# Rescheduling of the first projection's statistics and transposes, of the PSUM pool used for the Q/K transposes, and of the dense work interleaved with attention

A Trainium2 kernel in Tile, reviewed for correctness before it was run.

## The reference

~~~python
import jax, jax.numpy as jnp
from jax import lax
import numpy as np
D_MODEL = 1024
BATCH = 1
SEQ = 1024
DEPTH = 1
GRID_W = 64
NA_WIDTH = D_MODEL // 2
NA_HEADS = 8
NA_HEAD_DIM = NA_WIDTH // NA_HEADS
WIN_ROWS_MAX = 8
WIN_COLS = 16
POOL_WIDTH = D_MODEL - NA_WIDTH
POOL_WINDOWS = (2, 4, 8, 16)
POOL_GROUPS = len(POOL_WINDOWS)
POOL_GROUP_DIM = POOL_WIDTH // POOL_GROUPS
MIX_WIDTH = NA_WIDTH + POOL_WIDTH
IN_WIDTH = 3 * NA_WIDTH + POOL_WIDTH
D_FF = -(-8 * D_MODEL // (3 * 256)) * 256
EPS = 1e-6
kernel_name = "hybrid_neighbourhood_attn_multiscale_pool_block"
def rms_norm(x, g):
    xf = x.astype(jnp.float32)
    y = xf * lax.rsqrt(jnp.mean(xf * xf, axis=-1, keepdims=True) + EPS)
    return (y * g.astype(jnp.float32)).astype(x.dtype)
def neighbourhood_attention(q, k, v, rpb):
    B, T, H, Dh = q.shape
    rows = T // GRID_W
    wr = min(WIN_ROWS_MAX, rows)
    q = q.reshape(B, rows, GRID_W, H, Dh)
    k = k.reshape(B, rows, GRID_W, H, Dh)
    v = v.reshape(B, rows, GRID_W, H, Dh)
    row_start = jnp.clip(jnp.arange(rows) - wr // 2, 0, rows - wr)
    cols = jnp.arange(GRID_W)
    col_idx = jnp.clip(cols - WIN_COLS // 2, 0, GRID_W - WIN_COLS)[:, None] + jnp.arange(WIN_COLS)
    col_rel = col_idx - cols[:, None] + (WIN_COLS - 1)
    rpb_cols = rpb.astype(jnp.float32)[:, :, col_rel]
    scale = Dh ** -0.5
    def one_row(r):
        rs = row_start[r]
        kb = lax.dynamic_slice_in_dim(k, rs, wr, axis=1)
        vb = lax.dynamic_slice_in_dim(v, rs, wr, axis=1)
        kg = kb[:, :, col_idx]
        vg = vb[:, :, col_idx]
        qr = lax.dynamic_index_in_dim(q, r, axis=1, keepdims=False)
        row_rel = rs + jnp.arange(wr) - r + (WIN_ROWS_MAX - 1)
        bias = jnp.transpose(rpb_cols[:, row_rel], (0, 2, 1, 3))
        s = jnp.einsum('bqhd,bwqkhd->bhqwk', qr, kg,
                       preferred_element_type=jnp.float32) * scale + bias[None]
        p = jax.nn.softmax(s.reshape(B, H, GRID_W, wr * WIN_COLS), axis=-1)
        p = p.reshape(B, H, GRID_W, wr, WIN_COLS).astype(v.dtype)
        return jnp.einsum('bhqwk,bwqkhd->bqhd', p, vg)
    out = lax.map(one_row, jnp.arange(rows))
    return jnp.moveaxis(out, 0, 1).reshape(B, T, H * Dh)
def multiscale_pool(u, w_pool, pool_scale):
    B, T, C = u.shape
    uf = u.astype(jnp.float32)
    csum = jnp.concatenate([jnp.zeros((B, 1, C), jnp.float32), jnp.cumsum(uf, axis=1)], axis=1)
    t = jnp.arange(T)
    outs = []
    for g, w in enumerate(POOL_WINDOWS):
        sl = slice(g * POOL_GROUP_DIM, (g + 1) * POOL_GROUP_DIM)
        lo = jnp.clip(t - w // 2, 0, T)
        hi = jnp.clip(t + w // 2, 0, T)
        cg = csum[:, :, sl]
        mean = (cg[:, hi] - cg[:, lo]) / (hi - lo).astype(jnp.float32)[:, None]
        outs.append(mean - uf[:, :, sl])
    d = jnp.stack(outs, axis=2).astype(u.dtype)
    y = jnp.einsum('btgc,gcd->btgd', d, w_pool).reshape(B, T, C)
    return y * pool_scale
def setup_inputs(seed: int = 0) -> dict:
    key = jax.random.key(seed)
    ks = jax.random.split(key, 14)
    f32 = jnp.float32
    nrm = lambda k, shape, fan_in: jax.random.normal(k, shape, f32) * fan_in ** -0.5
    gain = lambda k, shape: 1.0 + 0.02 * jax.random.normal(k, shape, f32)
    return {
        "x": jax.random.normal(ks[0], (BATCH, SEQ, D_MODEL), f32),
        "norm1_g": gain(ks[1], (DEPTH, D_MODEL)),
        "w_in": nrm(ks[2], (DEPTH, D_MODEL, IN_WIDTH), D_MODEL),
        "q_norm_g": gain(ks[3], (DEPTH, NA_HEAD_DIM)),
        "k_norm_g": gain(ks[4], (DEPTH, NA_HEAD_DIM)),
        "rpb": 0.1 * jax.random.normal(ks[5], (DEPTH, NA_HEADS, 2 * WIN_ROWS_MAX - 1, 2 * WIN_COLS - 1), f32),
        "w_pool": nrm(ks[6], (DEPTH, POOL_GROUPS, POOL_GROUP_DIM, POOL_GROUP_DIM), POOL_GROUP_DIM),
        "pool_scale": gain(ks[7], (DEPTH, POOL_WIDTH)),
        "w_out": nrm(ks[8], (DEPTH, MIX_WIDTH, D_MODEL), MIX_WIDTH),
        "norm2_g": gain(ks[9], (DEPTH, D_MODEL)),
        "w_gate": nrm(ks[10], (DEPTH, D_MODEL, D_FF), D_MODEL),
        "w_up": nrm(ks[11], (DEPTH, D_MODEL, D_FF), D_MODEL),
        "w_down": nrm(ks[12], (DEPTH, D_FF, D_MODEL), D_FF),
    }
def reference(x, norm1_g, w_in, q_norm_g, k_norm_g, rpb, w_pool, pool_scale, w_out,
              norm2_g, w_gate, w_up, w_down):
    B, T, _ = x.shape
    for l in range(DEPTH):
        h = rms_norm(x, norm1_g[l])
        proj = h @ w_in[l]
        q = proj[..., :NA_WIDTH].reshape(B, T, NA_HEADS, NA_HEAD_DIM)
        k = proj[..., NA_WIDTH:2 * NA_WIDTH].reshape(B, T, NA_HEADS, NA_HEAD_DIM)
        v = proj[..., 2 * NA_WIDTH:3 * NA_WIDTH].reshape(B, T, NA_HEADS, NA_HEAD_DIM)
        u = proj[..., 3 * NA_WIDTH:]
        q = rms_norm(q, q_norm_g[l])
        k = rms_norm(k, k_norm_g[l])
        a = neighbourhood_attention(q, k, v, rpb[l])
        p = multiscale_pool(u, w_pool[l], pool_scale[l])
        x = x + jnp.concatenate([a, p], axis=-1) @ w_out[l]
        h2 = rms_norm(x, norm2_g[l])
        x = x + (jax.nn.silu(h2 @ w_gate[l]) * (h2 @ w_up[l])) @ w_down[l]
    return x
_drawn_inputs = setup_inputs
def setup_inputs(seed=0):
    import zlib
    import numpy as np
    out = dict(_drawn_inputs(seed))
    spreads = {}
    factors = {'norm1_g': 4.401,
     'q_norm_g': 8.0,
     'k_norm_g': 8.0,
     'rpb': 17.868,
     'pool_scale': 4.978,
     'norm2_g': 12.57}
    for name, (base, spread) in spreads.items():
        noise = np.random.default_rng([zlib.crc32(name.encode()), seed]).standard_normal(out[name].shape)
        drawn = base * np.exp(spread * noise) if base else spread * noise
        out[name] = __import__('jax').numpy.asarray(drawn.astype(out[name].dtype))
    for name, factor in factors.items():
        out[name] = (out[name] * factor).astype(out[name].dtype)
    return out
~~~

## The kernel before

This version passed the check below.

Parts that the change does not touch are left out, as marked.

~~~python
from contextlib import ExitStack
from functools import partial
import concourse.bass as bass
import concourse.tile as tile
from concourse import mybir
from concourse._compat import with_exitstack
from concourse.masks import make_identity
F32 = mybir.dt.float32
F32R = mybir.dt.float32r
AF = mybir.ActivationFunctionType
ALU = mybir.AluOpType
AX = mybir.AxisListType
PSUM = bass.MemoryType.PSUM
P = 128
DM = 1024
T = 1024
KC = DM // P
NT = T // P
NPAIR = 4
HD = 64
DFF = 2816
NFC = DFF // P
EPS = 1e-6
NEG = -1.0e30
BIG = 3.0e38
CG0 = [0, 1, 3, 4]
COLPAT = [0, 1, 1, 2]
RQ = [[0, 1], [0, 1, 2], [1, 2, 3], [2, 3]]
KE = 2
W0 = 42
KSS = 6
WARM = 17
CYC = [3, 3, 3, 4, 4, 4, 4, 4, 4, 4, 4, 5, 5, 5, 4, 4]
R0 = 22
FIRST = [3, 3, 4, 4, 4, 4, 4, 4, 4, 4, 4]
CYC3 = CYC
WCYC = [1] + [2] * 10 + [3]
POOL_W = [2, 4, 8, 16]
DGROUPS = [3, 4, 4]
NPF = NFC // 2
EARLY = 4
RING = 10
SLOTS = 45
LEADP = 3
@with_exitstack
def hybrid_block(ctx, tc, xT, xt, w1, wu, rpbx, wpool, wout, wgu, wd, g2, sm, out):
    nc = tc.nc
    cp = ctx.enter_context(tc.tile_pool(name="cp", bufs=1))
    dp = ctx.enter_context(tc.tile_pool(name="dp", bufs=1, space=bass.MemoryType.DRAM))
    yd = [dp.tile([P, T], F32, name=f"yd_{g}") for g in range(4)]
    sp = ctx.enter_context(tc.tile_pool(name="sp", bufs=SLOTS))
    tq_ = ExitStack()
    tq = tq_.enter_context(tc.tile_pool(name="tq", bufs=3))
    mmp = ctx.enter_context(tc.tile_pool(name="mmp", bufs=3, space=PSUM))
    stp = ctx.enter_context(tc.tile_pool(name="stp", bufs=4, space=PSUM))
    pop = ctx.enter_context(tc.tile_pool(name="pop", bufs=1, space=PSUM))
    def slot(dt, name, shape=None):
        return sp.tile(shape or [P, 1024], dt, tag="t4", name=name)
    def touch(a):
        nc.gpsimd.memset(a.bitcast(F32)[:, 0:1], 0.0)
    def bank(pool, name):
        return pool.tile([P, 512], F32, tag="b", name=name)
    sm_sb = cp.tile([P, 14], F32, name="sm_sb")
    g1_sb, psc_sb, gqk = sm_sb[:, 0:8], sm_sb[:, 8:12], sm_sb[:, 12:14]
    qscale = cp.tile([P, 1], F32, name="qscale")
    ident = cp.tile([P, P], F32, name="ident")
    make_identity(nc, ident)
    vx = cp.tile([P, NT], F32, name="vx")
    evx = cp.tile([P, NT], F32, name="evx")
    rstd = cp.tile([P, NT], F32, name="rstd")
# ... lines 71 to 79 left out
    def rsqrt(pool, y, v, n, nm):
        a = pool.tile([P, max(n, 16)], F32, name=f"rsq_{nm}", tag=f"rsq{n}")[:, :n]
        keep(nc.scalar.activation(a, v, AF.Ln))
        keep(nc.scalar.activation(y, a, AF.Exp, scale=-0.5))
        keepd(nc.vector.tensor_tensor(out=a, in0=y, in1=y, op=ALU.mult))
        keepd(nc.vector.scalar_tensor_tensor(out=a, in0=a, scalar=-0.5, in1=v, op0=ALU.mult, op1=ALU.mult))
        keepd(nc.vector.scalar_tensor_tensor(out=y, in0=a, scalar=1.5, in1=y, op0=ALU.add, op1=ALU.mult))
    def keep(i):
        if pin_act:
            tc.keep_in_program_order(i)
    def keepd(i):
        if pin_dve:
            tc.keep_in_program_order(i)
    def split(h, l, src):
        keep(nc.scalar.copy(h, src))
        keepd(nc.vector.tensor_tensor(out=l, in0=src, in1=h.bitcast(F32), op=ALU.subtract))
    raws = {}
    def fetch(key, src, shape, mk=None):
        name = "raw_" + "_".join(str(i) for i in key)
        raws[key] = mk(name) if mk else slot(F32, name, shape)
        nc.sync.dma_start(out=raws[key], in_=src)
    def cook(key, h, l):
        split(h, l, raws.pop(key))
    def mm3(ps, lh, ll, rh, rl, start, stop):
        mm(ps, lh, rh, start=start, stop=False)
# ... lines 105 to 119 left out
    def cook_w1_(p, kk):
# ... lines 121 to 125 left out
        if p == kk == 0:
            raw = raws.pop(("w1", 0, 0))
            yield
            split(hs[:, 0], ls[:, 0], raw[:, 0])
            yield
            split(hs[:, 1], ls[:, 1], raw[:, 1])
        else:
            cook(("w1", p, kk), hs, ls)
    def cook_w1(p, kk):
        for _ in cook_w1_(p, kk):
            pass
    def cook_x_(k):
        raw = raws.pop(("x", k))
        h = slot(F32R, f"xh_{k}")
        l = slot(F32R, f"xl_{k}")
        n = 512 if k == 0 else T
        for c in range(0, T, n):
            cs = slice(c, c + n)
            keep(nc.scalar.activation(h[:, cs], raw[:, cs], AF.Copy, scale=g1_sb[:, k : k + 1]))
            nc.vector.scalar_tensor_tensor(
                out=l[:, cs],
                in0=raw[:, cs],
                scalar=g1_sb[:, k : k + 1],
                in1=h[:, cs].bitcast(F32),
                op0=ALU.mult,
                op1=ALU.subtract,
            )
            yield
        xh.append(h)
        xl.append(l)
    def cook_x(k):
        for _ in cook_x_(k):
            pass
    kT, qT, vn, vs = {}, {}, {}, {}
    def proj_mm(p, t, ps, k):
        mm3(
            ps[:, :384],
# ... lines 163 to 166 left out
            k == 0,
            k == KC - 1,
        )
    def proj_pass(p, t, ps, k, i):
        ts_ = slice(t * P, t * P + P)
        mm(
            ps[:, :384],
            (xl if i == 2 else xh)[k][:, ts_],
            (wp_l if i == 1 else wp_h)[p, k],
            start=k == 0 and i == 0,
            stop=k == KC - 1 and i == 2,
        )
    def proj_alloc(p):
        qh = slot(F32R, f"qh_{p}")
        ql = slot(F32R, f"ql_{p}")
        kh = slot(F32R, f"kh_{p}")
        kl = slot(F32R, f"kl_{p}")
        vnh = slot(F32R, f"vnh_{p}", [P, NT, P])
        vnl = slot(F32R, f"vnl_{p}", [P, NT, P])
        kT[p], qT[p], vn[p] = (kh, kl), (qh, ql), (vnh, vnl)
        for a in (qh, ql, kh, kl, vnh[:, 0], vnl[:, 0]):
            touch(a)
    qks = {}
    y8s = {}
    def proj_stats(p, tt, pss, mid=None):
        v8 = tq.tile([P, 8], F32, name=f"v8_{p}_{tt}", tag="v8")
        y8 = tq.tile([P, 8], F32, name=f"y8_{p}_{tt}", tag="y8")
        y8s[p, tt] = y8
        for i, ps in enumerate(pss):
            t = 2 * tt + i
            sq = tq.tile([P, 256], F32, name=f"sq_{p}_{t}", tag="sq", bufs=2)
            keep(nc.scalar.activation(sq, ps[:, :256], AF.Square))
            s4 = tq.tile([P, 4], F32, name=f"s4_{p}_{t}", tag="s4")
            keepd(
                nc.vector.tensor_reduce(
                    out=s4, in_=sq.rearrange("p (h d) -> p h d", d=HD), axis=AX.X, op=ALU.add
                )
            )
            keepd(
                nc.vector.tensor_scalar(
                    out=v8[:, 4 * i : 4 * i + 4],
                    in0=s4,
                    scalar1=1.0 / HD,
                    scalar2=evx[:, t : t + 1],
                    op0=ALU.mult,
                    op1=ALU.add,
                )
            )
        if mid:
            mid(p, 2 * tt, pss)
        rsqrt(tq, y8, v8, 8, f"q{p}_{tt}")
    def new_qn(p, t):
        return tq.tile([P, 256], F32, name=f"qn_{p}_{t}", tag="qn", bufs=5)
    def take(p, t, ps):
        qn = new_qn(p, t)
        nc.scalar.copy(qn, ps[:, :256])
        proj_vals(p, t, [ps])
        return qn
    def proj_norm(p, tt, pss):
        y8 = y8s.pop((p, tt))
        qk = []
        for i, ps in enumerate(pss):
            qn = new_qn(p, 2 * tt + i) if p == 0 else ps
            keepd(
                nc.vector.tensor_tensor(
                    out=qn.rearrange("p (h d) -> p h d", d=HD),
                    in0=ps[:, :256].rearrange("p (h d) -> p h d", d=HD),
                    in1=y8[:, 4 * i : 4 * i + 4].unsqueeze(2).to_broadcast([P, 4, HD]),
                    op=ALU.mult,
                )
            )
            qk.append(qn)
        qks[p, tt] = qk
    def proj_vals(p, t0, pss):
        vnh, vnl = vn[p]
        for t, ps in enumerate(pss, t0):
            keep(nc.scalar.activation(vnh[:, t, :], ps[:, 256:384], AF.Copy, scale=rstd[:, t : t + 1]))
            keepd(
                nc.vector.scalar_tensor_tensor(
                    out=vnl[:, t, :],
                    in0=ps[:, 256:384],
                    scalar=rstd[:, t : t + 1],
                    in1=vnh[:, t, :].bitcast(F32),
                    op0=ALU.mult,
                    op1=ALU.subtract,
                )
            )
    def proj_evac_a(p, tt, pss):
        proj_stats(p, tt, pss)
        proj_norm(p, tt, pss)
    def proj_evac_b(p, tt, pool=stp):
        (kh, kl), (qh, ql) = kT[p], qT[p]
        qk = qks.pop((p, tt))
        pt = bank(pool, f"qkt_{p}_{tt}")
        for s in range(2):
            for i in range(2):
                tr(
                    pt[:, s * 256 + i * P : s * 256 + i * P + P], qk[i][:, s * P : s * P + P], ident
                )
        c = slice(tt * 256, tt * 256 + 256)
        qo = [a.rearrange("p (h b q i) -> p h q b i", h=2, b=4, q=2)[:, tt // 2, tt % 2] for a in (qh, ql)]
        qi = pt[:, 0:256].rearrange("p (b i) -> p b i", b=4)
        keep(nc.scalar.activation(qo[0], qi, AF.Copy, scale=qscale))
        keepd(
            nc.vector.scalar_tensor_tensor(
                out=qo[1], in0=qi, scalar=qscale, in1=qo[0].bitcast(F32), op0=ALU.mult, op1=ALU.subtract
            )
        )
        split(kh[:, c], kl[:, c], pt[:, 256:512])
    def proj_shift(p):
        vs[p] = tuple(slot(F32R, f"vs{n}_{p}", [P, 2, 4, P]) for n in "hl")
        for nat, sh in zip(vn[p], vs[p]):
            n4 = nat.bitcast(F32).rearrange("p (r c) n -> p r c n", c=2)
            s4 = sh.bitcast(F32)
            nc.sync.dma_start(out=s4[0:96, 0], in_=n4[32:128, :, 0, :])
            nc.sync.dma_start(out=s4[96:128, 0], in_=n4[0:32, :, 1, :])
            nc.sync.dma_start(out=s4[0:32, 1], in_=n4[96:128, :, 0, :])
            nc.sync.dma_start(out=s4[32:128, 1], in_=n4[0:96, :, 1, :])
    mixf = {}
    wps = []
    def u_pool(up, hook):
        ones = up.tile([P, P], F32, name="ones", bufs=1)
        nc.gpsimd.memset(ones, 1.0)
        edge = up.tile([P, 4, 16], F32, name="edge", bufs=1)
        for g, w in enumerate(POOL_W):
            h = w // 2
            for t in range(h):
# ... lines 294 to 297 left out
        for half in range(2):
            ps = bank(stp, f"rb_{half}")
            dg = up.tile([P, 4, P], F32, name=f"dg_{half}", tag="dg", bufs=1)
            for i in range(4):
                t = 4 * half + i
                nc.vector.tensor_scalar(
                    out=dg[:, i], in0=ident, scalar1=rstd[:, t : t + 1], scalar2=None, op0=ALU.mult
                )
            mm(ps, ones, dg.rearrange("p i n -> p (i n)"), start=True, stop=True)
            nc.vector.tensor_copy(rb[:, half * 512 : half * 512 + 512], ps)
        us = {}
        def u_mm(g):
            wh, wl = wus[g]
            u = up.tile([P, T + 32], F32, name=f"u_{g}", tag="u")
            us[g] = u
            nc.gpsimd.memset(u[:, 0:16], 0.0)
            nc.gpsimd.memset(u[:, T + 16 : T + 32], 0.0)
            uv = u[:, 16 : 16 + T].rearrange("p (r k c e) -> p r c k e", r=4, k=4, c=8)
            rv = rb.rearrange("p (r c k e) -> p r c k e", r=4, c=8, k=4)
            for half in range(2):
                ps = bank(mmp, f"pu_{g}_{half}")
                hs = slice(half * 512, half * 512 + 512)
                for k in range(KC):
                    mm3(ps, wh[:, k], wl[:, k], xh[k][:, hs], xl[k][:, hs], k == 0, k == KC - 1)
                pv = ps.rearrange("p (r c k e) -> p r c k e", r=2, c=8, k=4)
                for i in range(2):
                    R = 2 * half + i
                    nc.vector.tensor_tensor(out=uv[:, R], in0=pv[:, i], in1=rv[:, R], op=ALU.mult)
                if g == half == 0:
                    hook()
        def u_win(g):
            u = us[g]
            w = POOL_W[g]
            hw = w // 2
            cur = u
            step = 1
            while step < w:
                nx = up.tile([P, T + 32], F32, name=f"pw_{g}_{step}", tag="pw")
                m = step // 2
                lo, hi = (1, T + 32) if step == 1 else (step, T + 32 - step)
                if step == 1:
                    a, c = cur[:, 0 : T + 31], cur[:, 1 : T + 32]
                else:
                    a, c = cur[:, lo - m : hi - m], cur[:, lo + m : hi + m]
                nc.vector.tensor_tensor(out=nx[:, lo:hi], in0=a, in1=c, op=ALU.add)
                cur = nx
                step *= 2
            o = 16
            nc.vector.tensor_tensor(
                out=cur[:, o : o + hw], in0=cur[:, o : o + hw], in1=edge[:, g, 0:hw], op=ALU.mult
            )
            if hw > 1:
                e0 = o + T - hw + 1
                nc.vector.tensor_tensor(
                    out=cur[:, e0 : e0 + hw - 1],
                    in0=cur[:, e0 : e0 + hw - 1],
                    in1=edge[:, g, 9 : 8 + hw],
                    op=ALU.mult,
                )
            d = slot(F32, f"d_{g}")
            dh = slot(F32R, f"dh_{g}")
            dl = slot(F32R, f"dl_{g}")
            nc.vector.scalar_tensor_tensor(
                out=d, in0=cur[:, o : o + T], scalar=1.0 / w, in1=u[:, o : o + T], op0=ALU.mult, op1=ALU.subtract
            )
            split(dh, dl, d)
            y = slot(F32, f"y_{g}")
            yv = y.rearrange("p (r c k e) -> p r k c e", r=4, c=8, k=4)
            wph, wpl = wps[0][:, g], wps[1][:, g]
            for half in range(2):
                ps = bank((stp, pop)[half], f"py_{g}_{half}")
                hs = slice(half * 512, half * 512 + 512)
                mm3(ps, wph, wpl, dh[:, hs], dl[:, hs], True, True)
                pv = ps.rearrange("p (r k c e) -> p r k c e", r=2, k=4, c=8)
                for i in range(2):
                    nc.scalar.activation(
                        yv[:, 2 * half + i], pv[:, i], AF.Copy, scale=psc_sb[:, g : g + 1]
                    )
            nc.sync.dma_start(out=yd[g], in_=y)
        for g in range(4):
# ... lines 378 to 380 left out
            if g < 3:
                cook_wu(g + 1)
            u_mm(g)
            if g:
                u_win(g - 1)
                cook_w1(1, g - 1)
        cook_w1(1, 3)
        return u_win
    wus = {}
    def fetch_wu(g):
        fetch(("wu", g), wu[g], [P, KC, P])
    def cook_wu(g):
        wus[g] = (slot(F32R, f"wuh_{g}", [P, KC, P]), slot(F32R, f"wul_{g}", [P, KC, P]))
        cook(("wu", g), *wus[g])
    su = ExitStack()
    up = su.enter_context(tc.tile_pool(name="up", bufs=2))
    fetch_first()
    warm = slot(F32R, "warm", [P, 256])
    nc.vector.memset(warm.bitcast(F32), 0.0)
    ps = bank(stp, "warm_ps")
    for _ in range(WARM):
        mm(ps[:, :256], warm[:, :P], warm, start=True, stop=True)
    for i in range(4):
# ... lines 404 to 406 left out
        fetch(("x", 2 * i + 1), xT[2 * i + 1], [P, T])
    for t in range(NT):
        fetch(("xt", t), xt[t], None)
    fetch_wu(0)
    fetch(("wp",), wpool, [P, 4, P])
    pin_act = True
    for i in range(4):
        if i:
            cook_w1(0, i)
            cook_x(2 * i)
        else:
            g = cook_w1_(0, 0)
            next(g)
            for _ in cook_x_(0):
                next(g, None)
        cook_x(2 * i + 1)
    ssx = cp.tile([P, NT], F32, name="ssx")
    for t in range(NT):
        raw = raws.pop(("xt", t))
        keep(nc.scalar.activation(raw, raw, AF.Square, accum_out=ssx[:, t : t + 1]))
    pin_act = False
    fetch_wu(1)
    proj_alloc(0)
    cook_wu(0)
    pj = [bank(pl, f"pj_0_{t}") for t, pl in enumerate((mmp, mmp, mmp, stp, stp, pop, stp, stp))]
    pin = True
    for k in range(KC):
        ts = range(8 if k < KE else 6)
        for h in ((0, 1, 2),) if k > 1 else ((0, 1), (2,)) if k else ((0,), (1,), (2,)):
            for t in ts:
                for i in h:
                    proj_pass(0, t, pj[t], k, i)
        if k == KSS:
            nc.vector.tensor_scalar(
                out=vx, in0=ssx, scalar1=1.0 / DM, scalar2=EPS, op0=ALU.mult, op1=ALU.add
            )
            nc.vector.tensor_scalar(out=evx, in0=vx, scalar1=EPS, scalar2=None, op0=ALU.mult)
            rsqrt(tq, rstd, vx, NT, "x")
            nc.vector.scalar_tensor_tensor(
                out=qscale, in0=gqk[:, 0:1], scalar=-(HD**-0.5), in1=gqk[:, 1:2], op0=ALU.mult, op1=ALU.mult
            )
    pin_act = pin_dve = True
    def pair(tt):
        pss = pj[2 * tt : 2 * tt + 2]
        proj_stats(0, tt, pss, proj_vals)
        proj_norm(0, tt, pss)
    def turn(tt):
        proj_evac_b(0, tt, (mmp, mmp, pop, stp)[tt])
    pair(0)
    pair(1)
    for k in range(KE, KC):
        proj_mm(0, 6, pj[6], k)
    turn(0)
    pair(2)
    for k in range(KE, KC):
        if k == 5:
            turn(1)
        proj_mm(0, 7, pj[7], k)
    turn(2)
    pair(3)
    pin = pin_act = pin_dve = False
    wp_hl = slot(F32R, "wp_hl", [P, 2, 4, P])
    wps += [wp_hl[:, 0], wp_hl[:, 1]]
    cook(("wp",), *wps)
    u_win = u_pool(up, lambda: turn(3))
    def attn_alloc(p):
        mf = slot(F32, f"mixf_{p}")
        mixf[p] = mf
        touch(mf)
        proj_shift(p)
    nbs = {}
    def load_bias(p, b):
        for H in range(2):
            if b == 2:
                nbs[p, 2, H] = nbs[p, 1, H]
                continue
            nb = ap.tile([P, 2, 384], F32, name=f"nb_{p}_{b}_{H}", tag="nb", bufs=4)
            nc.sync.dma_start(out=nb, in_=rpbx[p, COLPAT[b], :, H])
            nc.gpsimd.tensor_scalar(out=nb, in0=nb, scalar1=-1.0, scalar2=1.0, op0=ALU.mult, op1=ALU.mult)
            nbs[p, b, H] = nb
    blocks = [(p, b) for p in range(NPAIR) for b in range(4)]
    es = {}
    HH = [(H, j) for H in range(2) for j in range(2)]
    def scores(p, b):
        kv = [a.rearrange("p (r n) -> p r n", n=256) for a in kT[p]]
        qv = [a.rearrange("p (h b n) -> p h b n", h=2, b=4) for a in qT[p]]
        c0 = CG0[b] * 32
        pss = {(H, j): bank(stp, f"s_{p}_{b}_{H}_{j}") for H, j in HH}
        for H in range(2):
            for n, (x, y) in enumerate(((0, 0), (0, 1), (1, 0))):
                for j in range(2):
                    js = slice(64 * j, 64 * j + 64)
                    mm(
                        pss[H, j][:, :384],
                        qv[x][js, H, b],
                        kv[y][js, H : H + 3, c0 : c0 + P],
# ... lines 503 to 506 left out
        for H in range(2):
            sm = tp.tile([P, 2], F32, name=f"sm_{p}_{b}_{H}", tag="sm")
            r = tp.tile([P, 2], F32, name=f"r_{p}_{b}_{H}", tag="r")
            for j in range(2):
                e[H, j] = tp.tile([P, 384], F32, name=f"e_{p}_{b}_{H}_{j}", tag="e", bufs=8)
                m = tp.tile([P, 1], F32, name=f"m_{p}_{b}_{H}_{j}", tag="m", bufs=4)
                nc.vector.tensor_tensor_reduce(
                    out=e[H, j],
                    in0=pss[H, j][:, :384],
                    in1=nbs[p, b, H][:, j],
                    scale=1.0,
                    scalar=BIG,
                    op0=ALU.add,
                    op1=ALU.min,
                    accum_out=m,
                )
                nc.scalar.activation(
                    e[H, j], e[H, j], AF.Exp, bias=m, scale=-1.0, accum_out=sm[:, j : j + 1]
                )
            nc.vector.reciprocal(r, sm)
            for j in range(2):
                a = e[H, j]
                def norm(out, in0, s1):
                    nc.gpsimd.tensor_scalar(
                        out=out, in0=in0, scalar1=s1, scalar2=1.0, op0=ALU.mult, op1=ALU.mult
                    )
                rj = r[:, j : j + 1]
                if H == 0:
                    norm(a, a, rj)
                else:
                    norm(e[0, j][0:64, 256:384], a[0:64, 0:128], rj[0:64])
                    norm(a[:, 128:384], a[:, 128:384], rj)
    def transposes(p, b):
        e = es.pop((p, b))
        pts = [bank(stp, f"pt_{p}_{b}_{j}") for j in range(3)]
        for j in range(2):
            for i in range(5):
                src = e[0, j][:, i * P : i * P + P] if i < 3 else e[1, j][:, (i - 2) * P : (i - 1) * P]
                tr(pts[2][:, j * P : j * P + P] if i == 4 else pts[j][:, i * P : i * P + P], src, ident)
        for j in range(2):
            split(pthl[0][:, j, 0:512], pthl[1][:, j, 0:512], pts[j])
# ... lines 548 to 550 left out
    def values(p, b):
        po = bank(pop, f"po_{p}_{b}")
        pv = po.rearrange("p (j n) -> p j n", j=2)
        for R in range(4):
# ... lines 555 to 557 left out
            if b == 0 or b == 3:
                vh, vl = (a[:, 2 * R + (b == 3), :] for a in vn[p])
            else:
                vh, vl = (a[:, b - 1, R, :] for a in vs[p])
            ph, pl = (a[:, :, base : base + nq] for a in pthl)
            mm(dst, vh, ph, start=R == 0, stop=False, skip_group_check=True)
            mm(dst, vh, pl, start=False, stop=False, skip_group_check=True)
            mm(dst, vl, ph, start=False, stop=R == 3, skip_group_check=True)
        mv = mixf[p].rearrange("p (q b i) -> p q b i", q=4, b=4)
        for j in range(2):
            pr = slice(64 * j, 64 * j + 64)
            nc.scalar.copy(mv[pr, :, b, :], pv[pr, j].rearrange("p (q i) -> p q i", q=4))
    def step(v, more):
        if v < len(blocks):
            if v % 4 == 0:
                attn_alloc(v // 4)
            scores(*blocks[v])
            if v + 1 < len(blocks):
                load_bias(*blocks[v + 1])
        if 1 < v <= len(blocks):
            values(*blocks[v - 2])
        more(4 * v)
        more(4 * v + 1)
        if 0 < v <= len(blocks):
            transposes(*blocks[v - 1])
        more(4 * v + 2)
        more(4 * v + 3)
    late = []
    def flush():
        while late:
            proj_evac_b(late.pop(), 3)
    def g_proj(p):
        proj_alloc(p)
        last = p + 1 == NPAIR
        qns = {}
        def finish(t, ps):
            qns[t] = take(p, t, ps)
            if t % 2:
                proj_evac_a(p, t // 2, [qns.pop(t - 1), qns.pop(t)])
                if t > 1:
                    proj_evac_b(p, t // 2 - 1)
        def together(ts, hook):
            pss = [bank(mmp, f"pj_{p}_{t}") for t in ts]
            for kk in range(4):
                for t, ps in zip(ts, pss):
                    for k in (2 * kk, 2 * kk + 1):
                        proj_mm(p, t, ps, k)
                        yield
                hook(kk)
            for t, ps in zip(ts, pss):
                finish(t, ps)
        yield from together((0, 1), lambda kk: flush() if kk == 2 else None)
        for t in range(2, NT - 3 * last):
            ps = bank(mmp, f"pj_{p}_{t}")
            for k in range(KC):
                proj_mm(p, t, ps, k)
                yield
            finish(t, ps)
            if last:
                if t == 2:
                    for g in range(4):
                        mixf[4 + g] = slot(F32, f"yr_{g}")
                        nc.sync.dma_start(out=mixf[4 + g], in_=yd[g])
            else:
                if t == 5:
                    fetch_w1(p + 1, 0)
                if t == 6:
                    cook_w1(p + 1, 0)
        if last:
            yield from together((5, 6, 7), first_wo)
        late.append(p)
        if p + 1 < NPAIR:
            for i in range(1, 4):
                fetch_w1(p + 1, i)
                cook_w1(p + 1, i)
    mix = {}
    def alloc_mix(cs, hfs=(0, 1)):
        if len(cs) == 2:
            for hf in hfs:
                for nm in range(2):
                    s_ = slot(F32R, f"mx_{cs[0]}_{hf}_{nm}", [P, 2, 512])
                    for i, c in enumerate(cs):
                        mix[c, hf, nm] = s_[:, i]
        else:
            for nm in range(2):
                s_ = slot(F32R, f"mx_{cs[0]}_{nm}")
                for hf in range(2):
                    mix[cs[0], hf, nm] = s_[:, 512 * hf : 512 * hf + 512]
    def split_mix(c, hf, eh=nc.scalar, el=nc.gpsimd):
        src = mixf[c][:, 512 * hf : 512 * hf + 512]
        h, l = mix[c, hf, 0], mix[c, hf, 1]
        if eh is nc.scalar:
            eh.copy(h, src)
        else:
            eh.tensor_copy(h, src)
        el.tensor_tensor(out=l, in0=src, in1=h.bitcast(F32), op=ALU.subtract)
    def first_mix(cs):
        alloc_mix(cs, (0,))
        split_mix(cs[0], 0, nc.gpsimd, nc.vector)
        split_mix(cs[1], 0, nc.scalar, nc.vector)
    def first_wo(kk):
        if kk == 0:
            fetch_wo(2, 0)
# ... lines 661 to 674 left out
    def cook_wo(c2, nh):
        ts_ = [slot(F32R, f"wo_{c2}_{nh}_{nm}", [P, 2, 512]) for nm in range(2)]
        raw = raws.pop(("wo", c2, nh))
        for i in range(2):
            split(ts_[0][:, i], ts_[1][:, i], raw[:, i])
        for i in range(2):
            for nm in range(2):
                wo[2 * c2 + i, nh, nm] = ts_[nm][:, i]
    def w_out(t, nh, cs, n):
        ps = bank(stp if n else mmp, f"pw_{t}_{nh}_{n}")
        ns = slice(nh * 512, nh * 512 + 512)
        ts_ = slice(t % 4 * P, t % 4 * P + P)
        hf = t // 4
        for i, c in enumerate(cs):
            mm3(
                ps,
# ... lines 691 to 696 left out
            )
            yield
        nc.vector.tensor_tensor(out=x2[t][:, ns], in0=ps, in1=x2[t][:, ns], op=ALU.add)
    six = (4, 5, 6, 7, 0, 1)
    eight = six + (2, 3)
    x2 = []
    def g_dense():
        for p in range(1, 4):
            yield from g_proj(p)
        for cs in ((4, 5), (6, 7), (0, 1)):
            alloc_mix(cs, (1,))
        x2.extend(slot(F32, f"x2_{t}") for t in range(4))
        for t in range(4):
            nc.sync.dma_start(out=x2[t], in_=xt[t])
        yield "wo"
        for c2 in (2, 3):
            fetch_wo(c2, 1)
        gs = [w_out(t, 0, six, 0) for t in range(3)]
        for i in range(len(six)):
            for g in gs:
                next(g)
                yield
        for g in gs:
            next(g, None)
        yield from w_out(3, 0, six, 0)
        cook_wo(2, 1)
        fetch_wo(0, 1)
# ... lines 724 to 728 left out
        for t in range(4):
            for i, _ in enumerate(w_out(t, 1, six, 0)):
                if i % 3 == 2 and t < 3:
                    split_mix(six[2 * t + i // 3], 1, nc.scalar, (nc.gpsimd, nc.vector)[i // 3])
                yield
            x2.append(slot(F32, f"x2_{4 + t}"))
            nc.sync.dma_start(out=x2[4 + t], in_=xt[4 + t])
            if t == 1:
# ... lines 737 to 742 left out
        for t in (4, 5):
            gs[t - 4] = w_out(t, 0, eight, 0)
            for _ in six:
                next(gs[t - 4])
                yield
        tail.extend(gs[:2])
    tail = []
# ... lines 750 to 756 left out
    run(R0)
    u_win(3)
    su.close()
    sa = ExitStack()
    ap = sa.enter_context(tc.tile_pool(name="ap", bufs=1))
    tp = sa.enter_context(tc.tile_pool(name="tp", bufs=3))
    pthl = [ap.tile([P, 2, 640], F32R, name=f"pt_{h}") for h in "hl"]
    load_bias(0, 0)
    def more(u):
        if u < 11:
            run(FIRST[u])
        elif u < 43:
            run((CYC if u < 27 else CYC3)[(u - 11) % 16])
        elif u == 43:
            run(1000)
        elif u > W0:
            run(WCYC[min(u - W0 - 1, len(WCYC) - 1)])
    for v in range(len(blocks) + 1):
        if v % 4 == 3:
            flush()
        step(v, more)
    run(1000)
    values(*blocks[-1])
    pin = False
    sa.close()
    alloc_mix((3,))
    for hf in range(2):
        split_mix(3, hf)
    for t in range(4):
        for nh in range(2):
            for _ in w_out(t, nh, (2, 3), 1):
                pass
    for g in tail:
        for _ in g:
            pass
    tq_.close()
    sm2 = ctx.enter_context(tc.tile_pool(name="sm2", bufs=3))
    rg = ctx.enter_context(tc.tile_pool(name="rg", bufs=RING))
    x2d = [dp.tile([P, DM], F32, name=f"x2d_{t}") for t in range(NT)]
    gsd = [dp.tile([7, P, 512], F32, name=f"gsd_{f}") for f in range(NPF)]
    g2b = slot(F32, "g2b")
    nc.sync.dma_start(out=g2b, in_=g2.to_broadcast([P, DM]))
    junk = slot(F32, "junk")
    banks2 = (mmp, mmp, pop)
    nbk = 0
    ACTO = {}
    h2 = {}
    def act_op(o):
        ACTO[o] = [
            [slot(F32R, f"b{o}_{q}_{nm}", [P, 2, 512]) for nm in "hl"] for q in range(2)
        ]
    def turn_op(o, tt, srcs):
        nonlocal nbk
        ts_ = slice(tt % 2 * 256, tt % 2 * 256 + 256)
        for q in range(2):
            pt = bank(banks2[nbk % 3], f"ht_{o}_{tt}_{q}")
            nbk += 1
            for s in range(2):
                for i in range(2):
                    k = 2 * q + s
                    tr(
                        pt[:, s * 256 + i * P : s * 256 + i * P + P], srcs[i][:, k * P : k * P + P], ident
                    )
            hi, lo = ACTO[o][q]
            split(hi[:, :, ts_], lo[:, :, ts_], pt.rearrange("p (s n) -> p s n", s=2))
    def norm2(tt):
        v = sm2.tile([P, 16], F32, name=f"v2_{tt}", tag="v2")[:, :2]
        y = sm2.tile([P, 16], F32, name=f"y2_{tt}", tag="y2")[:, :2]
        for i in range(2):
            t = 2 * tt + i
            ss = sm2.tile([P, 16], F32, name=f"s2_{t}", tag="s2")[:, :1]
            nc.scalar.dma_start(out=x2d[t], in_=x2[t])
            nc.scalar.activation(junk, x2[t], AF.Square, accum_out=ss)
            nc.vector.tensor_scalar(
                out=v[:, i : i + 1], in0=ss, scalar1=1.0 / DM, scalar2=EPS, op0=ALU.mult, op1=ALU.add
            )
        rsqrt(sm2, y, v, 2, f"h{tt}")
        for i in range(2):
            t = 2 * tt + i
            h2[t] = x2[t]
            nc.vector.scalar_tensor_tensor(
                out=h2[t], in0=x2[t], scalar=y[:, i : i + 1], in1=g2b, op0=ALU.mult, op1=ALU.mult
            )
        if tt < 2:
# ... lines 841 to 845 left out
        for i in range(2):
            t = 2 * tt + i
            a, b_ = h2.pop(t - 4), h2.pop(t)
            a0, a1, b0, b1 = a[:, :512], a[:, 512:], b_[:, :512], b_[:, 512:]
            nc.vector.tensor_tensor(out=a0, in0=b0, in1=a0, op=ALU.subtract)
            nc.vector.tensor_tensor(out=t2[:, i], in0=b1, in1=a0, op=ALU.subtract)
            nc.gpsimd.tensor_tensor(out=b0, in0=b1, in1=b0, op=ALU.subtract)
            nc.gpsimd.tensor_tensor(out=a1, in0=a1, in1=t2[:, i], op=ALU.subtract)
            lows.append((a0, a1))
            highs.append((b0, b1))
        src = {
            "t2": [t2[:, 0], t2[:, 1]],
            "t3": [h[0] for h in highs],
# ... lines 859 to 861 left out
        }
        for o in src:
            turn_op(o, tt - 2, src[o])
    MF = [(m, f) for f in range(NPF) for m in range(2)]
    raww, sums, wop = {}, {}, {}
    def fetch_w(i):
        m, f = MF[i]
        raww[i] = []
        for j in range(2):
            r = slot(F32, f"raw_{'gu'[m]}_{f}_{j}", [P, 2, 512])
            nc.sync.dma_start(out=r, in_=wgu[m, f, j])
            raww[i].append(r)
        (r0, r1) = raww[i]
        sums[i] = {"11": r0[:, 0], "12": r1[:, 0], "22": r1[:, 1], "s3": r0[:, 1], "s4": r1[:, 0]}
# ... lines 876 to 908 left out
    def new_res(i):
        m, f = MF[i]
        res[i] = [
            rg.tile([P, 2, 512], F32, tag="w", name=f"{'gu'[m]}r_{f}_{c}") for c in range(2)
        ]
    def add(out, ps, b_):
        nc.vector.tensor_tensor(out=out, in0=ps, in1=b_, op=ALU.add)
    def settle(i, c, l, src):
        if i % 2 == 0:
            nc.scalar.activation(res[i][c][:, l], src, AF.Silu)
# ... lines 919 to 926 left out
    def second(i, ps):
        product(i, ps, "12", "21", True)
        settle(i, 0, 0, ps)
    def rest(i, y, z, w, after, mid=None):
        a, b_ = res[i]
        u2, u3 = a[:, 1], b_[:, 1]
# ... lines 933 to 1002 left out
    LATE = ("s2", "s3", "s1", "22", "s4")
# ... lines 1004 to 1042 left out
    ORDER = ((0, "11"), (1, "21"), (4, "t2"), (5, "t3"), (2, "t4"), (3, "t1"), (6, "22"))
    SUMS = {"t2": (("t1", "12", "11"), ("t2", "22", "t1")), "t3": (("t3", "22", "12"), ("t4", "21", "t2"))}
# ... lines 1045 to 1074 left out
    def split_b(g, o, bo, x):
        p0, n = halves[g][x]
        b_ = []
        for nm in "hl":
            if nm == "h" or g == 0:
                t = rg.tile([P, 2, 512], F32R, tag="w", name=f"db{bo}_{p0}_{nm}")
# ... lines 1081 to 1138 left out
    A, B = sets
    PLAN = ((A, False), (A, True), (B, False), (A, False), (A, True), (B, False), (B, True))
    DEST = (None, (0, 0), None, (1, 1), (1, 0), (1, 1), (0, 1))
# ... lines 1142 to 1206 left out
):
# ... lines 1208 to 1217 left out
    small += [np.tile(np.asarray(g)[0], 2)[None] for g in (q_norm_g, k_norm_g)]
# ... lines 1219 to 1232 left out
    args = [
        nc.dram_tensor(f"in_{n}", a.shape, mybir.dt.from_np(a.dtype), kind="ExternalInput").ap()
        for n, a in arrays.items()
    ]
    out = nc.dram_tensor("out_x", (NT, P, DM), F32, kind="ExternalOutput").ap()
# ... lines 1238 to 1246 left out
~~~

## The change

In code order, all eight token tiles of the first projection now finish before their evacuation starts. The statistics are split into three stages, so the input-norm chain overlaps with the first pair, and half of the input sums of squares move to the Vector engine. The first pair-projection's Q/K transposes are spread between the u-branch matmuls. In the attention phase these transposes move from the score pool `stp` to `mmp`, the late flush moves inside `step`, the last projection closes with two joint tiles instead of three, and the w_out pacing is retuned to match.

~~~diff
--- before.py
+++ after.py
@@ -27,15 +27,14 @@
 COLPAT = [0, 1, 1, 2]
 RQ = [[0, 1], [0, 1, 2], [1, 2, 3], [2, 3]]
 KE = 2
 W0 = 42
-KSS = 6
 WARM = 17
 CYC = [3, 3, 3, 4, 4, 4, 4, 4, 4, 4, 4, 5, 5, 5, 4, 4]
 R0 = 22
 FIRST = [3, 3, 4, 4, 4, 4, 4, 4, 4, 4, 4]
 CYC3 = CYC
-WCYC = [1] + [2] * 10 + [3]
+WCYC = [1, 4, 4, 1, 1] + [2] * 6 + [3]
 POOL_W = [2, 4, 8, 16]
 DGROUPS = [3, 4, 4]
 NPF = NFC // 2
 EARLY = 4
@@ -187,22 +186,26 @@
         for a in (qh, ql, kh, kl, vnh[:, 0], vnl[:, 0]):
             touch(a)
     qks = {}
     y8s = {}
-    def proj_stats(p, tt, pss, mid=None):
-        v8 = tq.tile([P, 8], F32, name=f"v8_{p}_{tt}", tag="v8")
-        y8 = tq.tile([P, 8], F32, name=f"y8_{p}_{tt}", tag="y8")
-        y8s[p, tt] = y8
-        for i, ps in enumerate(pss):
+    v8s = {}
+    def stats_a(p, tt, srcs):
+        v8s[p, tt] = []
+        for i, src in enumerate(srcs):
             t = 2 * tt + i
             sq = tq.tile([P, 256], F32, name=f"sq_{p}_{t}", tag="sq", bufs=2)
-            keep(nc.scalar.activation(sq, ps[:, :256], AF.Square))
+            keep(nc.scalar.activation(sq, src[:, :256], AF.Square))
             s4 = tq.tile([P, 4], F32, name=f"s4_{p}_{t}", tag="s4")
             keepd(
                 nc.vector.tensor_reduce(
                     out=s4, in_=sq.rearrange("p (h d) -> p h d", d=HD), axis=AX.X, op=ALU.add
                 )
             )
+            v8s[p, tt].append(s4)
+    def stats_b(p, tt):
+        v8 = tq.tile([P, 8], F32, name=f"v8_{p}_{tt}", tag="v8")
+        for i, s4 in enumerate(v8s[p, tt]):
+            t = 2 * tt + i
             keepd(
                 nc.vector.tensor_scalar(
                     out=v8[:, 4 * i : 4 * i + 4],
                     in0=s4,
@@ -211,11 +214,13 @@
                     op0=ALU.mult,
                     op1=ALU.add,
                 )
             )
-        if mid:
-            mid(p, 2 * tt, pss)
-        rsqrt(tq, y8, v8, 8, f"q{p}_{tt}")
+        v8s[p, tt] = v8
+    def stats_c(p, tt):
+        y8 = tq.tile([P, 8], F32, name=f"y8_{p}_{tt}", tag="y8")
+        y8s[p, tt] = y8
+        rsqrt(tq, y8, v8s.pop((p, tt)), 8, f"q{p}_{tt}")
     def new_qn(p, t):
         return tq.tile([P, 256], F32, name=f"qn_{p}_{t}", tag="qn", bufs=5)
     def take(p, t, ps):
         qn = new_qn(p, t)
@@ -251,11 +256,13 @@
                     op1=ALU.subtract,
                 )
             )
     def proj_evac_a(p, tt, pss):
-        proj_stats(p, tt, pss)
+        stats_a(p, tt, pss)
+        stats_b(p, tt)
+        stats_c(p, tt)
         proj_norm(p, tt, pss)
-    def proj_evac_b(p, tt, pool=stp):
+    def proj_evac_b(p, tt, pool=mmp):
         (kh, kl), (qh, ql) = kT[p], qT[p]
         qk = qks.pop((p, tt))
         pt = bank(pool, f"qkt_{p}_{tt}")
         for s in range(2):
@@ -322,10 +329,10 @@
                 pv = ps.rearrange("p (r c k e) -> p r c k e", r=2, c=8, k=4)
                 for i in range(2):
                     R = 2 * half + i
                     nc.vector.tensor_tensor(out=uv[:, R], in0=pv[:, i], in1=rv[:, R], op=ALU.mult)
-                if g == half == 0:
-                    hook()
+                if 2 * g + half < 3:
+                    hook(2 * g + half + 1)
         def u_win(g):
             u = us[g]
             w = POOL_W[g]
             hw = w // 2
@@ -422,54 +429,60 @@
         cook_x(2 * i + 1)
     ssx = cp.tile([P, NT], F32, name="ssx")
     for t in range(NT):
         raw = raws.pop(("xt", t))
-        keep(nc.scalar.activation(raw, raw, AF.Square, accum_out=ssx[:, t : t + 1]))
+        acc = ssx[:, t : t + 1]
+        if t % 2:
+            nc.vector.tensor_tensor_reduce(
+                out=raw, in0=raw, in1=raw, scale=1.0, scalar=0.0, op0=ALU.mult, op1=ALU.add, accum_out=acc
+            )
+        else:
+            keep(nc.scalar.activation(raw, raw, AF.Square, accum_out=acc))
     pin_act = False
     fetch_wu(1)
     proj_alloc(0)
-    cook_wu(0)
     pj = [bank(pl, f"pj_0_{t}") for t, pl in enumerate((mmp, mmp, mmp, stp, stp, pop, stp, stp))]
     pin = True
     for k in range(KC):
         ts = range(8 if k < KE else 6)
         for h in ((0, 1, 2),) if k > 1 else ((0, 1), (2,)) if k else ((0,), (1,), (2,)):
             for t in ts:
                 for i in h:
                     proj_pass(0, t, pj[t], k, i)
-        if k == KSS:
-            nc.vector.tensor_scalar(
-                out=vx, in0=ssx, scalar1=1.0 / DM, scalar2=EPS, op0=ALU.mult, op1=ALU.add
-            )
-            nc.vector.tensor_scalar(out=evx, in0=vx, scalar1=EPS, scalar2=None, op0=ALU.mult)
-            rsqrt(tq, rstd, vx, NT, "x")
-            nc.vector.scalar_tensor_tensor(
-                out=qscale, in0=gqk[:, 0:1], scalar=-(HD**-0.5), in1=gqk[:, 1:2], op0=ALU.mult, op1=ALU.mult
-            )
+    for t in (6, 7):
+        for k in range(KE, KC):
+            proj_mm(0, t, pj[t], k)
     pin_act = pin_dve = True
+    stats_a(0, 0, pj[:2])
+    keepd(nc.vector.tensor_scalar(out=vx, in0=ssx, scalar1=1.0 / DM, scalar2=EPS, op0=ALU.mult, op1=ALU.add))
+    keepd(nc.vector.tensor_scalar(out=evx, in0=vx, scalar1=EPS, scalar2=None, op0=ALU.mult))
+    stats_b(0, 0)
+    rsqrt(tq, rstd, vx, NT, "x")
+    stats_c(0, 0)
+    proj_norm(0, 0, pj[:2])
+    cook_wu(0)
+    keepd(
+        nc.vector.scalar_tensor_tensor(
+            out=qscale, in0=gqk[:, 0:1], scalar=-(HD**-0.5), in1=gqk[:, 1:2], op0=ALU.mult, op1=ALU.mult
+        )
+    )
+    proj_vals(0, 0, pj[:2])
     def pair(tt):
         pss = pj[2 * tt : 2 * tt + 2]
-        proj_stats(0, tt, pss, proj_vals)
+        stats_a(0, tt, pss)
+        stats_b(0, tt)
+        proj_vals(0, 2 * tt, pss)
+        stats_c(0, tt)
         proj_norm(0, tt, pss)
-    def turn(tt):
-        proj_evac_b(0, tt, (mmp, mmp, pop, stp)[tt])
-    pair(0)
+    proj_evac_b(0, 0)
     pair(1)
-    for k in range(KE, KC):
-        proj_mm(0, 6, pj[6], k)
-    turn(0)
     pair(2)
-    for k in range(KE, KC):
-        if k == 5:
-            turn(1)
-        proj_mm(0, 7, pj[7], k)
-    turn(2)
     pair(3)
     pin = pin_act = pin_dve = False
     wp_hl = slot(F32R, "wp_hl", [P, 2, 4, P])
     wps += [wp_hl[:, 0], wp_hl[:, 1]]
     cook(("wp",), *wps)
-    u_win = u_pool(up, lambda: turn(3))
+    u_win = u_pool(up, lambda tt: proj_evac_b(0, tt))
     def attn_alloc(p):
         mf = slot(F32, f"mixf_{p}")
         mixf[p] = mf
         touch(mf)
@@ -577,8 +590,10 @@
         if 1 < v <= len(blocks):
             values(*blocks[v - 2])
         more(4 * v)
         more(4 * v + 1)
+        if v % 4 == 3:
+            flush()
         if 0 < v <= len(blocks):
             transposes(*blocks[v - 1])
         more(4 * v + 2)
         more(4 * v + 3)
@@ -606,9 +621,9 @@
                 hook(kk)
             for t, ps in zip(ts, pss):
                 finish(t, ps)
         yield from together((0, 1), lambda kk: flush() if kk == 2 else None)
-        for t in range(2, NT - 3 * last):
+        for t in range(2, NT - 2 * last):
             ps = bank(mmp, f"pj_{p}_{t}")
             for k in range(KC):
                 proj_mm(p, t, ps, k)
                 yield
@@ -623,9 +638,9 @@
                     fetch_w1(p + 1, 0)
                 if t == 6:
                     cook_w1(p + 1, 0)
         if last:
-            yield from together((5, 6, 7), first_wo)
+            yield from together((6, 7), first_wo)
         late.append(p)
         if p + 1 < NPAIR:
             for i in range(1, 4):
                 fetch_w1(p + 1, i)
@@ -771,10 +786,8 @@
             run(1000)
         elif u > W0:
             run(WCYC[min(u - W0 - 1, len(WCYC) - 1)])
     for v in range(len(blocks) + 1):
-        if v % 4 == 3:
-            flush()
         step(v, more)
     run(1000)
     values(*blocks[-1])
     pin = False
~~~

## The check

The check is the build for the chip, then a run in the instruction-level simulator with its race detector on. The run must end, and the outputs must be finite and agree with the reference within bounds. The ways it can end:

A. it passes
B. a data race: two accesses to the same memory (SBUF, PSUM or DRAM) that nothing orders, a PSUM bank conflict among them
C. a semaphore race: a wait that different increments can meet, or an increment or clear that is not ordered with a wait and can change what the wait sees
D. deadlock or hang: instructions wait on each other for ever, whether the build finds the cycle, the simulator stops, or the run times out
E. NaN or inf turns up in an output or on the way
F. wrong values: finite, but they differ from the reference by more than the check allows
G. a read of memory that was never written or still holds another tile's data, or an access out of bounds
H. the build refuses the kernel: no space, an operand or instruction that the hardware rules do not allow, or a check of the builder such as low-precision accumulation
I. the chip stops the program with an error

## The review, before the run

**Startup statistics.** The odd `xt` tiles use `tensor_tensor_reduce` with `scalar=0.0`, mult then add, in place on identical patterns. This matches the seeded use in `scores`, so it gives the sum of squares. `vx`, `evx`, `rstd` and `qscale` are all written before `proj_vals`, `proj_evac_b(0, 0)` and `dg` read them. `s4` has 3 buffers and two are live between `stats_a` and `stats_b`. The dictionary hand-over through `v8s` and `y8s` is consistent. Safe.

**qn, 5 buffers.** Pair 0 frees its two tiles through `proj_evac_b(0, 0)`. Pairs 1 to 3 then need six, while the next transposes only come in `hook(1)`. The write of `qn_0_7` must therefore wait for later code. By then `pin = pin_act = pin_dve = False`. `qkt_0_1` needs a free bank of `mmp`, its inputs `qn_0_2` and `qn_0_3`, and the first write of `pu_0_0`, and none of these depends on `qn_0_7`. Later ready work may go ahead, so this is a delay and not a cycle.

**Hooks.** `2 * g + half < 3` gives calls 1, 2, 3, once each, all before `scores(0, 0)`. Safe.

**t4 slots.** The first-write order around `cook_wu(0)` is unchanged: `wu_1` raw, six projection tiles, then `wuh_0`/`wul_0`. Safe.

**Dense schedule counts.** Each `g_proj` still yields 64 times; the last is 16 + 32 + 16. R0 + FIRST is 22 + 42 = 64, and CYC sums to 64 twice. So 192 yields are spent by u = 42. At u = 43 (v = 10) `run(1000)` finishes `g_proj(3)`, executes `late.append(3)` and evidently stops at `yield "wo"`.

**mmp, 3 banks, flushes at v = 3 and v = 7.** The flush now sits after `more(4*v+1)`. For v = 3, units 11, 12 and 13 have run 3 + 3 + 3 = 9 yields of the next projection. Two banks are open (`pj_2_0`, `pj_2_1`) and `qkt_1_3` takes the third. The case v = 7 is the same. Safe.

**mmp, flush at v = 11.** This place deserves the least trust. `late` holds 3. Before the flush, `more(44)` runs `WCYC[1]` = 4 and `more(45)` runs `WCYC[2]` = 4, so 8 yields of this loop:

`gs = [w_out(t, 0, six, 0) for t in range(3)]` … `for g in gs: next(g); yield`

Each generator begins with `bank(stp if n else mmp, ...)`, and n is 0. After three yields `pw_0_0_0`, `pw_1_0_0` and `pw_2_0_0` hold all three mmp banks. Each needs six accumulating steps and then the `x2` add, so none finishes before 18 yields. At yield 8 two have three steps and one has two.

Then `flush()` calls `proj_evac_b(3, 3)`, whose default is now `pool=mmp`. `qkt_3_3` is a fourth tile in a three-bank tag. Its first `tr` needs a bank that only the remaining w_out matmuls and their adds can release. Those matmuls come later in the code.

PE order decides the outcome. The assignment of `pin` for attention is in lines not shown. However, `pin = False` after the last `values` and the unit-by-unit interleaving mean PE is kept in program order there. The transposes then wait for a bank, the matmuls that would free it wait behind the transposes, and nothing else can break the cycle. The slot scheduler should report this while building.

The old code avoided it twice: the transposes used `stp`, and the flush ran before `more(44)`. The old pacing of 2 + 2 would not help either, because three yields already fill the pool. No other flush runs between `late.append(3)` and this point.

**Rest.** `together((6, 7), first_wo)` uses two banks, and `qkt_3_2` has the third. At most four qn tiles are live there. Numerics are otherwise unchanged. Tile orders PSUM bank accesses, so a race or collision is unlikely.

Chances: A 10%, B 1%, C 1%, D 83%, E 1%, F 1%, G 1%, H 2%, I 0%.

Forecast: D.

## The result

The version deadlocked.

~~~text
DeadlockException: Deadlock detected!
Tile nb_3_3_0_3537 (needed by I-3538, InstDMACopy from kernel.py::497) is waiting for a slot of tag 'nb' of pool 'ap' (bufs=4); all of that tag's slots are held by nb_3_0_0_3147, nb_3_0_1_3150, nb_3_1_0_3289, nb_3_1_1_3292.
Tile qkt_3_3_3199 (needed by I-3200, InstMatmult from kernel.py::76) is waiting for a slot of tag 'b' of pool 'mmp' (bufs=3); all of that tag's slots are held by pw_0_0_0_3172, pw_1_0_0_3176, pw_2_0_0_3180.
Tile mx_4_1_1_3090 (needed by I-3489, InstTensorTensor from kernel.py::668) is waiting for a slot of tag 't4' of pool 'sp' (bufs=45); all of that tag's slots are held by kh_3_2339, kl_3_2340, mixf_0_1136, mixf_1_1798, mixf_2_2524, mixf_3_3233, mx_0_0_0_3028, mx_0_0_1_3029, mx_4_0_0_2959, mx_4_0_1_2960, mx_4_1_0_3089, mx_6_0_0_2983, mx_6_0_1_2984, qh_3_2337, ql_3_2338, raw_wo_1_0_3474, raw_wo_1_1_3476, vnh_2_1615, vnh_3_2341, vnl_2_1616, vnl_3_2342, vsh_2_2526, vsh_3_3235, vsl_2_2527, vsl_3_3236, wo_0_0_0_3046, wo_0_0_1_3047, wo_0_1_0_3468, wo_0_1_1_3469, wo_2_0_0_2977, wo_2_0_1_2978, wo_2_1_0_ [cut]
If the tiles on a line above must be live at the same time, raise bufs= for their tag or give some of them another tag.
  line 1254, in kernel: with tile.TileContext(nc, schedule_with_timeline_sim=True) as tc:
~~~

## The repair

A later version passed the same check. Against the failing version:

~~~diff
--- before.py
+++ after.py
@@ -470,24 +470,27 @@
         pss = pj[2 * tt : 2 * tt + 2]
         stats_a(0, tt, pss)
         stats_b(0, tt)
         proj_vals(0, 2 * tt, pss)
         stats_c(0, tt)
         proj_norm(0, tt, pss)
     proj_evac_b(0, 0)
     pair(1)
     pair(2)
-    pair(3)
     pin = pin_act = pin_dve = False
     wp_hl = slot(F32R, "wp_hl", [P, 2, 4, P])
     wps += [wp_hl[:, 0], wp_hl[:, 1]]
     cook(("wp",), *wps)
-    u_win = u_pool(up, lambda tt: proj_evac_b(0, tt))
+    def hook(tt):
+        proj_evac_b(0, tt)
+        if tt == 1:
+            pair(3)
+    u_win = u_pool(up, hook)
     def attn_alloc(p):
         mf = slot(F32, f"mixf_{p}")
         mixf[p] = mf
         touch(mf)
         proj_shift(p)
     nbs = {}
     def load_bias(p, b):
         for H in range(2):
             if b == 2:
@@ -594,19 +597,19 @@
         if v % 4 == 3:
             flush()
         if 0 < v <= len(blocks):
             transposes(*blocks[v - 1])
         more(4 * v + 2)
         more(4 * v + 3)
     late = []
     def flush():
         while late:
-            proj_evac_b(late.pop(), 3)
+            proj_evac_b(late.pop(), 3, stp)
     def g_proj(p):
         proj_alloc(p)
         last = p + 1 == NPAIR
         qns = {}
         def finish(t, ps):
             qns[t] = take(p, t, ps)
             if t % 2:
                 proj_evac_a(p, t // 2, [qns.pop(t - 1), qns.pop(t)])
                 if t > 1:
~~~

## Which parts matter

Each of these was run through the same check:

- only the part of the repair at lines 484 to 484 (from `u_win = u_pool(up, lambda tt: proj_evac_b(0, tt))`) of the failing version: deadlocked, as before
- only the part of the repair at lines 603 to 603 (from `proj_evac_b(late.pop(), 3)`) of the failing version: passed the check

## Why

**The fault.** Two edits combine. The default of `proj_evac_b` became `pool=mmp`, which `flush` inherits through `proj_evac_b(late.pop(), 3)`. The flush for `v % 4 == 3` also moved inside `step`, after `more(4 * v)` and `more(4 * v + 1)`.

**Code order at v = 11.**

1. At u = 43, in v = 10, `run(1000)` finishes the last `g_proj`, so `late` holds 3. The body of `run` is left out, but it evidently stops at `yield "wo"`.
2. In v = 11, `more(44)` runs `WCYC[1]` = 4 yields and `more(45)` runs `WCYC[2]` = 4. These are eight steps over `gs = [w_out(t, 0, six, 0) for t in range(3)]`.
3. The first three of them open `pw_0_0_0`, `pw_1_0_0` and `pw_2_0_0`. With `n` equal to 0 each takes a bank of `mmp`, which has three.
4. Then `flush()` calls `proj_evac_b(3, 3)`, and `qkt_3_3` asks for a fourth bank.

The tool's numbers fit this. The tiles 3172, 3176 and 3180 are four apart, which is one tile plus the three matmuls of one `mm3`. From 3180 to 3199 there is room for that step's three matmuls and five more steps of three, which makes eight steps in all.

**Who waits for whom.** The holders come earlier in code than the waiter. What frees them comes later: ten of the eighteen accumulating steps remain, followed by the three `x2` adds. By the pacing, those adds are not reached before u = 52, in v = 13. The Tensor engine, kept in code order, must issue the transposes of `qkt_3_3` first. They wait for a bank that only the matmuls behind them can lead to freeing. This is the second of the three waiting lines in the message.

**The other two lines look like consequences.** The slots waited for by `nb_3_3_0` belong to biases that the scores of blocks (3, 0) and later must read. Those scores follow the flush. The `t4` slots waited for by `mx_4_1_1` include `kh_3`, `kl_3`, `qh_3` and `ql_3`, which the same scores read. No run tests these lines separately, but the one-line repair cleared the whole report.

**The repair.** The change to `proj_evac_b(late.pop(), 3, stp)` alone passed, so it is the cure. It removes the cycle and does not merely quiet the check. When the flush asks for an `stp` bank at v = 11, the four banks of that pool are held by `scores` of the same step. Their readers, the `tensor_tensor_reduce` instructions, come before the flush in code and need nothing from the Tensor engine behind it.

The part that introduces `hook` deadlocked as before when applied alone. That run keeps the earlier `pair(3)` and adds a second call, so it does not test the move itself, but it shows that this part does not cure the fault. The removal of the earlier `pair(3)` was not listed as a run of its own. The passing one-line run shows that neither part is needed to cure this fault.

**Not settled.** The assignment that pins the Tensor engine during attention is in lines left out. The deadlock and the later `pin = False` imply it. Keeping `mmp` but flushing before `more(44)`, as the old code did, would by this count find no `pw` bank open (not run). Restoring the old `WCYC` alone would not help, because 2 + 2 yields already open all three banks (not run).

## On a chip

The build stops, so no program reaches the chip. A program with this order, these banks and a wait for the bank to be free would hang there too: the Trainium skill's tensor-engine page, "TensorE: Matmul & The Clock Gate", says that matmuls start and complete in program order, so the transposes would wait on a bank whose freeing depends on matmuls queued behind them.

## The review in hindsight

The review was right in letter and in cause. The deciding step was to count yields up to the moved flush instead of judging the pool change by itself: "After three yields `pw_0_0_0`, `pw_1_0_0` and `pw_2_0_0` hold all three mmp banks." The tool names exactly these three holders and `qkt_3_3` as the waiter.

Separating v = 11 from v = 3 and v = 7 mattered, because at the earlier flushes only two `mmp` banks are open. The review also marked that the pin during attention is not in the printed lines and inferred it from `pin = False`. Its reading of the `qn` buffers as "a delay and not a cycle" is borne out as far as the cycle goes: the version with only the flush line repaired keeps `pair(3)` where it was, and it passed.

It did not foresee the two further waiting lines, for `nb` and `t4`, which look like consequences of the same stall.

## What to carry to other kernels

When a helper's default PSUM pool changes, go through every caller, including those that rely on the default, and count the banks open in the new pool at that point in the interleaving. Interleaved generators that each open an accumulating bank on their first step can fill a pool after as few yields as it has banks, and they hold it until the read that follows their last step. When the first write of a new tile is on an engine kept in program order, it must not wait for a holder whose release depends on work that comes later on that engine. A call that is safe on the first trips can fail on a later one, where a different phase of the work owns the pool.
